# A change to a kernel

A Trainium2 kernel in raw Bass. Each change is traced through the code before it is run; then its result is given, and at the end why.

## The inputs

From the reference program:

~~~python
D_MODEL = 1024
BATCH = 1
SEQ = 1024
DEPTH = 2
CTX_LEN = 256
GRID_W = 64
N_MIXERS = 2
NA_HEADS = 16
NA_HEAD_DIM = D_MODEL // NA_HEADS
NA_WIN_ROWS = 8
NA_WIN_COLS = 16
DIFF_HEADS = 8
DIFF_HEAD_DIM = D_MODEL // (2 * DIFF_HEADS)
ROPE_THETA = 10000.0
Q_BLOCK = 128
N_EXPERTS = 16
N_GROUPS = 4
EXPERTS_PER_GROUP = N_EXPERTS // N_GROUPS
TOP_K = 2
D_EXPERT = 1024
N_MOD = 6
NORM_EPS = 1e-6
N_NA_LAYERS = (DEPTH + 1) // 2
N_DIFF_LAYERS = DEPTH // 2
kernel_name = "hybrid_natten_diffattn_grouped_moe_dit"
_drawn_inputs = setup_inputs
def setup_inputs(seed: int = 0) -> dict:
    key = jax.random.key(seed)
    ks = jax.random.split(key, 19)
    d = D_MODEL
    inv = d ** -0.5
    def normal(k, shape, std):
        return jax.random.normal(k, shape, jnp.float32) * std
    return {
        "x": normal(ks[0], (BATCH, SEQ, d), 1.0),
        "c": normal(ks[1], (BATCH, d), 1.0),
        "ctx": normal(ks[2], (BATCH, CTX_LEN, d), 1.0),
        "c_ctx": normal(ks[3], (d,), 1.0),
        "mod_w": normal(ks[4], (DEPTH, d, N_MOD * d), 0.5 * inv),
        "mod_b": normal(ks[5], (DEPTH, N_MOD * d), 0.02),
        "norm_mix": 1.0 + normal(ks[6], (DEPTH, d), 0.02),
        "norm_ffn": 1.0 + normal(ks[7], (DEPTH, d), 0.02),
        "w_qkv": normal(ks[8], (DEPTH, d, 3 * d), inv),
        "w_o": normal(ks[9], (DEPTH, d, d), inv),
        "na_rpb": normal(ks[10], (N_NA_LAYERS, NA_HEADS, 2 * NA_WIN_ROWS - 1, 2 * NA_WIN_COLS - 1), 0.1),
        "diff_lambda": normal(ks[11], (N_DIFF_LAYERS, 4, DIFF_HEAD_DIM), 0.1),
        "diff_subln": 1.0 + normal(ks[12], (N_DIFF_LAYERS, 2 * DIFF_HEAD_DIM), 0.02),
        "router_w": normal(ks[13], (d, N_EXPERTS), inv),
        "router_b": normal(ks[14], (N_EXPERTS,), 0.01),
        "expert_w_gate": normal(ks[15], (DEPTH, N_EXPERTS, d, D_EXPERT), inv),
        "expert_w_up": normal(ks[16], (DEPTH, N_EXPERTS, d, D_EXPERT), inv),
        "expert_w_down": normal(ks[17], (DEPTH, N_EXPERTS, D_EXPERT, d), D_EXPERT ** -0.5),
        "final_norm": 1.0 + normal(ks[18], (d,), 0.02),
    }
def setup_inputs(seed=0):
    import zlib
    import numpy as np
    out = dict(_drawn_inputs(seed))
    spreads = {}
    factors = {'norm_mix': 3.398, 'na_rpb': 4.908, 'diff_subln': 8.0, 'final_norm': 2.908}
    for name, (base, spread) in spreads.items():
        noise = np.random.default_rng([zlib.crc32(name.encode()), seed]).standard_normal(out[name].shape)
        drawn = base * np.exp(spread * noise) if base else spread * noise
        out[name] = jnp.asarray(drawn.astype(out[name].dtype))
    for name, factor in factors.items():
        out[name] = (out[name] * factor).astype(out[name].dtype)
    return out
~~~

## The kernel

This version passes the check below. Parts that the changes do not touch are left out, as marked.

~~~python
import math
from contextlib import ExitStack
import concourse.bass as bass
import numpy as np
from concourse import mybir
F32 = mybir.dt.float32
I32 = mybir.dt.int32
ACT = mybir.ActivationFunctionType
ALU = mybir.AluOpType
AX = mybir.AxisListType
P = 128
D = 1024
KD = D // P
SEQ, CTX = 1024, 256
LT, CT = SEQ // P, CTX // P
# ... lines 16 to 25 left out
GROUPS = D // P
# ... lines 27 to 111 left out
def build(nc, a):
# ... lines 113 to 134 left out
    with top:
# ... lines 136 to 239 left out
        def normed(l, mode, T, source, hT=None, rw=None, attn=None, wq=None, w_in=None):
            with ExitStack() as c:
# ... lines 242 to 256 left out
                if mode != "final":
# ... lines 258 to 271 left out
                NROWS = 16 if mode == "final" else 32 * streams
# ... lines 273 to 282 left out
                def _(sp):
                    if mode == "final":
# ... lines 285 to 305 left out
                    if mode != "mix":
                        for t in range(T):
                            sp.wait_ge(s_h, t + 1)
                            if mode == "final":
# ... lines 310 to 315 left out
                def _(pe):
# ... lines 317 to 357 left out
                    for u in step_range:
# ... lines 359 to 362 left out
                        elif mode != "final" and at(u, L_TR):
# ... lines 364 to 373 left out
                def _(act):
                    for u in step_range:
# ... lines 376 to 386 left out
                        if mode != "final" and at(u, L_EV):
# ... lines 388 to 405 left out
                def _(dve):
                    if source == "project":
                        dve.wait_ge(wo_in, 16 * (4 + streams))
                    for u in step_range:
# ... lines 410 to 429 left out
                        elif at(u, L_SC):
                            t = u - L_SC
                            if t >= 3:
                                if mode != "final":
# ... lines 434 to 439 left out
                            nc.vector.scalar_tensor_tensor(out=hr[:, t % 3, :], in0=x[:, t, :], scalar=rstd[:, t:t + 1],
                                                           in1=ab[:, 2 * (t >= LT), :], op0=ALU.mult, op1=ALU.mult
                                                           ).then_inc(s_h if mode == "final" else s_sc, 1)
# ... lines 443 to 447 left out
                        if mode != "final" and at(u, L_EV) and on_act(u - L_EV) == 1:
# ... lines 449 to 497 left out
        def neighbourhood(hT, oT, wo_in, wq, w_in):
            with ExitStack() as c:
# ... lines 500 to 527 left out
                s_mm, s_qk, s_v, s_S, s_pre, s_max, s_exp, s_rl, s_nm, s_T, s_pT, s_o, s_oT, s_raw, s_tab = (
# ... lines 529 to 557 left out
                NR = r0[-1]
# ... lines 559 to 564 left out
                def _(sp):
# ... lines 566 to 617 left out
                    for g in range(2 + NPIECE // NS, GROUPS):
# ... lines 619 to 621 left out
                    sp.wait_ge(s_mm, GROUPS * NM)
# ... lines 623 to 625 left out
                def _(pool):
# ... lines 627 to 652 left out
                    with pool.Fori(3, GROUPS) as g:
# ... lines 654 to 656 left out
                def _(pe):
# ... lines 658 to 685 left out
                    def scores(g, par, i):
                        t = order[i]
                        if i == 0:
                            pe.wait_ge(s_qk, g * NQK + NQK)
                        pe.wait_ge(s_pre, g * 2 * NS + 2 * i)
                        ps_ = parts(i)
                        for n, (c0, k0, w) in enumerate(ps_):
                            for h in range(2):
                                m = nc.tensor.matmul(S(h, c0, c0 + w), qT[half(h), par, t * P:(t + 1) * P], kT[half(h), par, k0:k0 + w],
                                                     start=True, stop=True)
                                if n == len(ps_) - 1:
                                    m.then_inc(s_S, 1)
                    def transposes(g, i, first=False):
                        n = len(near_keys(order[i]))
                        for h in range(2):
# ... lines 701 to 703 left out
                            m.then_inc(s_T, 1)
                        if n > 4:
# ... lines 706 to 709 left out
                            m.then_inc(s_T, 1)
                    def values(g, par, i, first):
                        if i == 0:
                            pe.wait_ge(s_v, g * 3 + 3)
                        pe.wait_ge(s_pT, g * NR + r0[i + 1])
# ... lines 715 to 722 left out
                    def modulate(g, i):
                        p = g * NS + i
                        pe.wait_ge(s_pT, g * NR + r0[i + 1] + 1)
# ... lines 726 to 731 left out
                    def group(g, par, first=False, last=False, mod=False):
                        for i in range(NS):
                            values(g, par, i, first)
                            if i + 2 < NS:
                                scores(g, par, i + 2)
                            elif not last:
                                scores(g + 1, 1 - par, i + 2 - NS)
# ... lines 739 to 755 left out
                    scores(0, 0, 0)
                    tiles(ahead_bank[LATE], ahead[LATE], range(2))
                    scores(0, 0, 1)
# ... lines 759 to 763 left out
                    with pe.Fori(1, GROUPS // 2 - 1) as gg:
                        for par in range(2):
                            group(gg * 2 + par, par)
                    group(GROUPS - 2, 0)
                    group(GROUPS - 1, 1, last=True)
                @block.vector
                def _(dve):
# ... lines 771 to 828 left out
                    for g in range(GROUPS):
                        group(g, g % 2, last=g == GROUPS - 1)
                @block.scalar
                def _(act):
# ... lines 833 to 844 left out
                    def take_probs(g, i):
                        n = min(len(near_keys(order[i])), 4)
                        for h in range(2):
                            act.wait_ge(s_T, g * NR + r0[i] + h + 1)
                            nc.scalar.activation(pT[:, h, 0:n * P], PT(h)[:, 0:n * P], ACT.Copy).then_inc(s_pT, 1)
                        if rounds(i) > 2:
                            act.wait_ge(s_T, g * NR + r0[i] + 3)
# ... lines 852 to 871 left out
                    with act.Fori(0, GROUPS // 2 - 1) as gg:
                        for par in range(2):
                            group(gg * 2 + par, par)
                    group(GROUPS - 2, 0)
                    group(GROUPS - 1, 1, last=True)
        def differential(hT, oT, wo_in, wq, w_in):
            with ExitStack() as c:
# ... lines 879 to 887 left out
                maps = lambda g, t: spare if isinstance(g, int) and g == GROUPS - 1 and t % 2 else pr
# ... lines 889 to 902 left out
                s_mm, s_qk, s_v, s_S, s_pre, s_max, s_exp, s_T, s_pT, s_o, s_cf, s_dif, s_on, s_osb, s_oTp, s_oT, s_rop, s_sin, s_cos, s_rot, s_lin, s_lam, s_zero = (
# ... lines 904 to 917 left out
                NR = len(rounds)
# ... lines 919 to 923 left out
                def _(sp):
# ... lines 925 to 929 left out
                    for g in range(1, GROUPS):
# ... lines 931 to 933 left out
                    sp.wait_ge(s_mm, GROUPS * NM)
                    load_output_weights(sp, 1, hT, wo_in)
                @block.gpsimd
                def _(pool):
# ... lines 938 to 942 left out
                    def power(g, t):
                        pool.wait_ge(s_on, g * 4 * LT + 4 * t + 3)
                        nc.gpsimd.tensor_tensor(oss[:, 2:3], oss[:, 1:2], con[:, C_HALF:C_HALF + 1], ALU.pow).then_inc(s_on, 1)
                    def group(g, last):
                        for t in range(LT):
                            if 1 <= t <= NROT and not last:
                                cosine(g + 1, t - 1)
                            power(g, t)
                    for r in range(NROT):
                        cosine(0, r)
                    with pool.Fori(0, GROUPS - 1) as g:
                        group(g, False)
                    group(GROUPS - 1, True)
                @block.tensor
                def _(pe):
                    def some(b, z, ks):
                        kind, c0, w = z
                        for k in ks:
                            m = nc.tensor.matmul(bank(b, 0, w), wq[:, 0 if kind == "q" else 1, k, :], hT[:, k, c0:c0 + w],
                                                 start=k == 0, stop=k == KD - 1)
                        return m
                    def tiles(b, z, which):
                        kind, c0, w = z
                        for t in which:
                            for k in range(KD):
                                m = nc.tensor.matmul(bank(b, t * P, (t + 1) * P), hT[:, k, (c0 + t) * P:(c0 + t + 1) * P],
                                                     wq[:, 2, k, :], start=k == 0, stop=k == KD - 1)
                        return m
                    def project(g, n, part):
                        kind, c0, w = chunks[n]
                        if part == 0:
                            if n in (0, 1, NQK):
                                pe.wait_ge(w_in["qkv".index(kind)], (g + 1) * 16)
                            if n == 0:
                                pe.wait_ge(s_v, g * 3)
                            elif n <= NQK:
                                pe.wait_ge(s_qk, g * NQK + n)
                            else:
                                pe.wait_ge(s_v, g * 3 + n - NQK)
                        if kind == "v":
                            m = tiles(PROJ, chunks[n], range(w // 2) if part == 0 else range(w // 2, w))
                        else:
                            m = some(PROJ, chunks[n], range(KD // 2) if part == 0 else range(KD // 2, KD))
                        if part:
                            m.then_inc(s_mm, 1)
                    def partner(g, r, b):
                        pe.wait_ge(s_qk, g * NQK + r + 1)
                        nc.tensor.matmul(bank(b), con[:, C_PERM:C_PERM + P], rq[:, r % 2, :], start=True, stop=True).then_inc(s_rop, 1)
                    def scores(g, par, t, which, deep=False):
                        for n in which:
                            c0, w = pieces[n]
                            for m in range(2):
                                if n == 2:
                                    pe.wait_ge(s_pre, (g * LT + t) * NC + m + 1)
                                r = slice(m * HD, (m + 1) * HD)
                                if deep and n < 2:
                                    pe.wait_ge(s_pre, (g * LT + t) * NC + m - (3 if n else 1))
                                nc.tensor.matmul(S(m, n), qT[r, par, t * P:(t + 1) * P], kT[r, par, c0:c0 + w], start=True, stop=True).then_inc(s_S, 1)
                    def transposes(g, t, r):
                        if r == 0:
                            pe.wait_ge(s_dif, g * LT + t + 1)
                        i0, i1 = rounds[r]
                        for i in range(i0, i1):
                            mm = nc.tensor.transpose(bank(TB(r), (i - i0) * P, (i - i0 + 1) * P), maps(g, t)[0][:, i * P:(i + 1) * P], ident)
                        mm.then_inc(s_T, 1)
                    def pv(g, par, t, first):
                        pe.wait_ge(s_pT, (g * LT + t + 1) * NR)
                        if not first or t:
                            pe.wait_ge(s_on, (g * LT + t) * 4 - 3)
                        for i in range(NT):
                            mm = nc.tensor.matmul(O, pT[:, i * P:(i + 1) * P], V[:, par, i, :], start=i == 0, stop=i == NT - 1)
                        mm.then_inc(s_o, 1)
                    def out_transpose(g, t):
                        pe.wait_ge(s_osb, g * LT + t + 1)
                        nc.tensor.transpose(OT, osb[:, t % 2, :], ident).then_inc(s_oTp, 1)
                    def group(g, par, first=False, last=False):
                        for t in range(LT):
                            final = last and t == LT - 1
                            nxt = (g, par, t + 1) if t + 1 < LT else (g + 1, 1 - par, 0)
                            if t == LT - 1 and not last:
# ... lines 1023 to 1037 stand in the diff
                            if not last:
                                project(g + 1, t, 0)
                            if 1 <= t <= NROT and not last:
                                pe.wait_ge(s_sin, g * NROT + NROT + t)
                            if t == 0:
                                pe.wait_ge(s_v, g * 3 + 3)
                            pv(g, par, t, first)
                            if not last:
                                project(g + 1, t, 1)
                            if not final:
                                if t or not first:
                                    pe.wait_ge(s_oT, g * LT + t)
                                transposes(nxt[0], nxt[2], 0)
                                transposes(nxt[0], nxt[2], 1)
                    def last_group(g, par):
                        for t in range(LT):
                            if t == 0:
                                scores(g, par, 1, (0, 1))
                            elif t + 2 < LT:
                                scores(g, par, t + 2, (0, 1), deep=True)
                            pe.wait_ge(s_pT, (g * LT + t) * NR + 1)
                            if t:
                                out_transpose(g, t - 1)
                            else:
                                out_transpose(g - 1, LT - 1)
                            transposes(g, t, 2)
                            if t == 0:
                                scores(g, par, 1, (2,))
                                scores(g, par, 2, (0, 1), deep=True)
                                pe.wait_ge(s_v, g * 3 + 3)
                            elif t + 2 < LT:
                                scores(g, par, t + 2, (2,))
                            pv(g, par, t, False)
                            if t == 0:
                                scores(g, par, 2, (2,))
                            if t + 1 < LT:
                                pe.wait_ge(s_oT, g * LT + t)
                                transposes(g, t + 1, 0)
                                transposes(g, t + 1, 1)
                    pe.sem_inc(s_mm, len(EARLY))
                    some(ahead_bank[4], ahead[4], range(KD)).then_inc(s_mm, 1)
                    for r in range(2):
                        partner(0, r, EARLY_BANK[r])
                    pe.wait_ge(w_in[2], 16)
                    tiles(ahead_bank[5], ahead[5], range(4)).then_inc(s_mm, 1)
                    for r in range(2, NROT):
                        partner(0, r, EARLY_BANK[r])
                    tiles(ahead_bank[6], ahead[6], range(2)).then_inc(s_mm, 1)
                    pe.wait_ge(s_rot, NROT)
                    pe.wait_ge(s_qk, NQK)
                    scores(0, 0, 0, (0, 1, 2))
                    tiles(ahead_bank[LATE], ahead[LATE], range(4)).then_inc(s_mm, 1)
                    pe.wait_ge(s_v, 2)
                    transposes(0, 0, 0)
                    transposes(0, 0, 1)
                    group(0, 0, first=True)
                    group(1, 1)
                    with pe.Fori(1, GROUPS // 2 - 1) as gg:
                        for par in range(2):
                            group(gg * 2 + par, par)
                    group(GROUPS - 2, 0)
                    last_group(GROUPS - 1, 1)
                    pe.wait_ge(s_oT, GROUPS * LT - 1)
                    out_transpose(GROUPS - 1, LT - 1)
                @block.scalar
                def _(act):
                    act.wait_ge(s_lam, 2)
                    nc.scalar.activation(lams[:, 2:4], lams[:, 0:2], ACT.Exp).then_inc(s_lam, 1)
                    def take(g, par, n, b):
                        kind, c0, w = chunks[n]
                        act.wait_ge(s_mm, g * NM + n + 1)
                        if n < NROT:
                            if n >= 2:
                                act.wait_ge(s_rot, g * NROT + n - 1)
                            dst = rq[:, n % 2, :]
                        else:
                            dst = kT[:, par, c0:c0 + w]
                        nc.scalar.activation(dst, bank(b, 0, w), ACT.Copy, scale=SCALE if kind == "q" else 1.0).then_inc(s_qk, 1)
                    def exps(g, t):
                        act.wait_ge(s_max, g * LT + t + 1)
                        for m in range(2):
                            nc.scalar.activation(maps(g, t)[m], maps(g, t)[m], ACT.Exp, bias=nmx[:, m:m + 1], accum_out=ls[:, m:m + 1]).then_inc(s_exp, 1)
                    def take_probs(g, t, r):
                        i0, i1 = rounds[r]
                        act.wait_ge(s_T, (g * LT + t) * NR + r + 1)
                        nc.scalar.activation(pT[:, i0 * P:i1 * P], bank(TB(r), 0, (i1 - i0) * P), ACT.Copy).then_inc(s_pT, 1)
                    def outT(g, t):
                        act.wait_ge(s_oTp, g * LT + t + 1)
                        act.wait_ge(s_lam, 6)
                        nc.scalar.activation(oT[:, bass.ds(g * NTOK + t * P, P)], OT, ACT.Copy, scale=gsub[:, 0:1]).then_inc(s_oT, 1)
                    def group(g, par, first=False, last=False):
                        for t in range(LT):
                            take_probs(g, t, 2)
                            if t:
                                outT(g, t - 1)
                            elif not first:
                                outT(g - 1, LT - 1)
                            if last:
                                if t == 0:
                                    exps(g, 1)
                                if t + 2 < LT:
                                    exps(g, t + 2)
                            elif t + 1 < LT:
                                exps(g, t + 1)
                            else:
                                exps(g + 1, 0)
                            if t < NQK and not last:
                                take(g + 1, 1 - par, t, PROJ)
                            for r in range(2):
                                if t + 1 < LT:
                                    take_probs(g, t + 1, r)
                                elif not last:
                                    take_probs(g + 1, 0, r)
                    for n in range(NQK):
                        take(0, 0, n, ahead_bank[n])
                    exps(0, 0)
                    take_probs(0, 0, 0)
                    take_probs(0, 0, 1)
                    group(0, 0, first=True)
                    group(1, 1)
                    with act.Fori(1, GROUPS // 2 - 1) as gg:
                        for par in range(2):
                            group(gg * 2 + par, par)
                    group(GROUPS - 2, 0)
                    group(GROUPS - 1, 1, last=True)
                    outT(GROUPS - 1, LT - 1)
                @block.vector
                def _(dve):
                    dve.wait_ge(s_lin, 48)
                    for n in range(2):
                        nc.vector.tensor_tensor_reduce(out=lamt[:, n, :], in0=lam[:, 2 * n, :], in1=lam[:, 2 * n + 1, :],
                                                       scale=1.0, scalar=0.0, op0=ALU.mult, op1=ALU.add,
                                                       accum_out=lams[:, n:n + 1]).then_inc(s_lam, 1)
                    dve.wait_ge(s_lam, 3)
                    nc.vector.tensor_tensor(lams[:, 4:5], lams[:, 2:3], lams[:, 3:4], ALU.subtract).then_inc(s_lam, 1)
                    dve.wait_ge(s_lam, 4)
                    nc.vector.tensor_scalar(lams[:, 5:6], lams[:, 4:5], LAM_INIT, -1.0, ALU.add, ALU.mult).then_inc(s_lam, 1)
                    nc.vector.tensor_scalar(gsub[:, :], gsub[:, :], 1.0 - LAM_INIT, None, ALU.mult).then_inc(s_lam, 1)
                    dve.wait_ge(s_lam, 6)
                    dve.wait_ge(s_zero, 1)
                    def take_values(g, par, n, b, z=None):
                        kind, t0, w = z or chunks[n]
                        dve.wait_ge(s_mm, g * NM + n + 1)
                        nc.vector.tensor_copy(V[:, par, t0:t0 + w, :], bank(b, 0, w * P).rearrange("p (t n) -> p t n", n=P)).then_inc(s_v, 1)
                    def sine(g, par, r, b):
                        kind, c0, w = chunks[r]
                        dst = (qT if kind == "q" else kT)[:, par, cols(r)]
                        dve.wait_ge(s_rop, g * NROT + r + 1)
                        nc.vector.tensor_tensor(dst, bank(b), trig[:, 1, cols(r)], ALU.mult).then_inc(s_sin, 1)
                    def rotate(g, par, r):
                        kind, c0, w = chunks[r]
                        dst = (qT if kind == "q" else kT)[:, par, cols(r)]
                        dve.wait_ge(s_sin, g * NROT + r + 1)
                        dve.wait_ge(s_cos, g * NROT + r + 1)
                        nc.vector.tensor_tensor(dst, dst, rq[:, r % 2, :], ALU.add).then_inc(s_rot, 1)
                    def maxima(g, t):
# ... lines 1194 to 1199 stand in the diff
                                                               accum_out=mx[:, m, n:n + 1]).then_inc(s_pre, 1)
                        dve.wait_ge(s_pre, at + NC)
                        nc.vector.tensor_reduce(nmx[:, :], mx[:, :, :], AX.X, ALU.max, negate=True).then_inc(s_max, 1)
                    def combine(g, t):
                        n = g * LT + t
                        dve.wait_ge(s_exp, 2 * n + 2)
                        nc.vector.reciprocal(rl[:, t % 2, :], ls[:, :]).then_inc(s_cf, 1)
                        dve.wait_ge(s_cf, 2 * n + 1)
                        nc.vector.scalar_tensor_tensor(out=cf[:, :], in0=ls[:, 0:1], scalar=rl[:, t % 2, 1:2],
                                                       in1=lams[:, 5:6], op0=ALU.mult, op1=ALU.mult).then_inc(s_cf, 1)
                        dve.wait_ge(s_cf, 2 * n + 2)
                        nc.vector.scalar_tensor_tensor(out=maps(g, t)[0], in0=maps(g, t)[1], scalar=cf[:, 0:1], in1=maps(g, t)[0],
                                                       op0=ALU.mult, op1=ALU.add).then_inc(s_dif, 1)
                    def finish(g, t):
                        n = g * LT + t
                        dve.wait_ge(s_o, n + 1)
                        nc.vector.tensor_scalar(oraw[:, t % 2, :], O, rl[:, t % 2, 0:1], None, ALU.mult).then_inc(s_on, 1)
                        dve.wait_ge(s_on, 4 * n + 1)
                        nc.vector.tensor_tensor_reduce(out=osq[:, :], in0=oraw[:, t % 2, :], in1=oraw[:, t % 2, :], scale=1.0,
                                                       scalar=0.0, op0=ALU.mult, op1=ALU.add, accum_out=oss[:, 0:1]).then_inc(s_on, 1)
                        dve.wait_ge(s_on, 4 * n + 2)
                        nc.vector.tensor_scalar(oss[:, 1:2], oss[:, 0:1], 1.0 / P, EPS, ALU.mult, ALU.add).then_inc(s_on, 1)
                    def scale_out(g, t):
                        n = g * LT + t
                        dve.wait_ge(s_on, 4 * n + 4)
                        if n >= 2:
                            dve.wait_ge(s_oTp, n - 1)
                        nc.vector.tensor_scalar(osb[:, t % 2, :], oraw[:, t % 2, :], oss[:, 2:3], None, ALU.mult).then_inc(s_osb, 1)
                    for r in range(NROT):
                        sine(0, 0, r, EARLY_BANK[r])
                        rotate(0, 0, r)
                    for n in range(NQK, LATE):
                        take_values(0, 0, n, ahead_bank[n], ahead[n])
                    maxima(0, 0)
                    combine(0, 0)
                    take_values(0, 0, LATE, ahead_bank[LATE], ahead[LATE])
                    def last_group(g):
                        for t in range(LT):
                            if t == 0:
                                maxima(g, 1)
                            if t + 1 < LT:
                                combine(g, t + 1)
                            if t + 2 < LT:
                                maxima(g, t + 2)
                            finish(g, t)
                            scale_out(g, t)
                    for g in range(GROUPS):
                        last = g == GROUPS - 1
                        if last:
                            last_group(g)
                            break
                        for t in range(LT):
                            if t + 1 < LT:
                                maxima(g, t + 1)
                            elif not last:
                                maxima(g + 1, 0)
                            if 1 <= t <= NROT and not last:
                                sine(g + 1, 1 - g % 2, t - 1, PARTNER)
                            if t + 1 < LT:
                                combine(g, t + 1)
                            elif not last:
                                combine(g + 1, 0)
                            finish(g, t)
                            if 1 <= t <= NROT and not last:
                                rotate(g + 1, 1 - g % 2, t - 1)
                            if NQK <= t < NM and not last:
                                take_values(g + 1, 1 - g % 2, t, PROJ)
                            scale_out(g, t)
        def load_piece(sp, l, ring, p_in, e, q):
            part = lambda n: a[n].rearrange("l e d f -> (l e d) f")[bass.ds((e + l * NE) * D, D), :].rearrange("(k p) f -> p k f", p=P)
            if q < 4:
                sp.dma_start(ring[:, q, :, 0:256], part("expert_w_gate")[:, :, q * 256:(q + 1) * 256]).then_inc(p_in[q], 16)
                sp.dma_start(ring[:, q, :, 256:512], part("expert_w_up")[:, :, q * 256:(q + 1) * 256]).then_inc(p_in[q], 16)
            else:
                sp.dma_start(ring[:, q], part("expert_w_down")[:, :, (q - 4) * HALF:(q - 3) * HALF]).then_inc(p_in[q], 16)
        def experts(l, ring, p_in, token, gate, xg, s_xg):
            FB = D // P
            CM = ROOM_MAX
            F = FIRST[l]
            LASTB = BLOCKS0[l][F]
# ... lines 1280 to 1300 left out
            with ExitStack() as c:
# ... lines 1302 to 1342 left out
                sc, sel, msel, oh1, oh2, ohs, cum, pos, t16 = (r(n, W) for n in (
                    "scores", "sel", "masked", "first", "second", "chosen", "before", "pos", "t16"))
# ... lines 1345 to 2114 left out
~~~

## The check

Each version is built for the chip and then run in the instruction-level simulator with its race detector on. The run must end, and the outputs must be finite and agree with the reference within bounds. A version can fail by a data race, a semaphore race, a deadlock, NaN or inf, wrong values, a read of memory that it has not written, or a refusal by the build. The simulator fills memory that was never written with NaN and refuses most reads of bytes that still belong to an earlier tile.

## Change 1, to the kernel above

~~~diff
--- before.py
+++ after.py
@@ -1023,15 +1023,13 @@
                                 pe.wait_ge(s_rot, g * NROT + 2 * NROT)
                                 pe.wait_ge(s_qk, g * NQK + 2 * NQK)
                             if not final:
-                                scores(*nxt, (0, 1))
+                                scores(*nxt, (0, 1, 2))
                             pe.wait_ge(s_pT, (g * LT + t) * NR + 1)
                             if t:
                                 out_transpose(g, t - 1)
                             elif not first:
                                 out_transpose(g - 1, LT - 1)
                             transposes(g, t, 2)
-                            if not final:
-                                scores(*nxt, (2,))
                             if 1 <= t <= NROT and not last:
                                 pe.wait_ge(s_on, (g * LT + t) * 4 - 3)
                                 partner(g + 1, t - 1, PARTNER)
@@ -1194,6 +1192,8 @@
                         at = (g * LT + t) * NC
                         for n, (c0, w) in enumerate(pieces):
                             for m in range(2):
+                                if n == 2 and m == 0 and g * LT + t and (t == 0 or g < GROUPS - 1):
+                                    dve.wait_ge(s_T, (g * LT + t) * NR)
                                 dve.wait_ge(s_S, at + 2 * n + m + 1)
                                 nc.vector.tensor_tensor_reduce(out=maps(g, t)[m][:, c0:c0 + w], in0=S(m, n), in1=zero[:, 0:1].to_broadcast([P, w]),
                                                                scale=1.0, scalar=NEG, op0=ALU.add, op1=ALU.max,
~~~

### Trace

1. The diff, hunk by hunk.
   - Hunk 1, `group` on TensorE: `scores(*nxt, (0, 1))` becomes `(0, 1, 2)`, and the later `scores(*nxt, (2,))` goes. Piece 2 now precedes `out_transpose` and `transposes(g, t, 2)`. It touches PSUM `S(m, 2)`, reads of `qT`/`kT`, `s_S` and `s_pre`.
   - Hunk 2, `maxima` on VectorE: before piece 2, map 0, a wait `s_T >= (g * LT + t) * NR`, skipped for tile 0 and for t > 0 of the last group. It guards `maps(g, t)`.

2. Counts. `NR = len(rounds)`; ScalarE takes rounds 0, 1 and 2 per tile and `pv` waits `s_pT` at `(n+1)*NR`, so NR is 3. `pieces` and the `S` lambda are left out. `maxima` increments `s_pre` once per piece and map, so NC is 6 for the three pieces that `scores` names. `deep` waits at `NC - 1 + m` of the previous tile for piece 0, which is that tile's piece 2, map m. That fits pieces 0 and 2 sharing a bank per map.

3. Does the earlier piece-2 matmul hit a bank still being read? `scores` keeps `pe.wait_ge(s_pre, (g * LT + t) * NC + m + 1)` for n == 2. For tile 1 these are 7 and 8: piece 0 of map 0, then of map 1, already drained by VectorE. The wait travels with the call, so the same drain precedes the write. The Trainium skill's PSUM page makes a PE write beside another engine's access to one bank and quadrant an error; this completion wait keeps them apart.

4. Are the operands ready? At t = LT-1 with g = 0, `nxt` is (1, 1, 0). The waits `s_rot >= 2 * NROT` and `s_qk >= 2 * NQK` stand before the call. They cover rotated q and k and the context keys that ScalarE copies. Within a group they were met earlier.

5. What did the old place of piece 2 order? For ordinary groups `maps` returns the single `pr`. Tile n+1's maxima write it while `transposes(g, t, 2)` reads `maps(g, t)[0]`, tile n. Formerly piece 2's `s_S` came after that transpose on PE, and the skill's TensorE page says matmuls complete in program order. Now `s_S` gives no such order; is the new wait enough? For tile 1 it is `s_T >= 3`. Each tile's transposes add 1 per round, in order 0, 1, 2, so 3 means tile 0's round 2 has completed. Tile 2 needs 6, tile 56 needs 168. The transpose reads map 0 only, and the wait precedes both maps' piece-2 writes. Pieces 0 and 1 were already issued ahead of round 2, and rounds 0 and 1 precede them on PE. The write-after-read closes at the new line.

6. Last group. `maxima(7, 0)` is called from group 6 and t == 0 admits the wait: 168, correct since tile (6, 7) also uses `pr`. For t >= 1 the wait is skipped. `last_group` is unchanged: tile 1 uses `spare`, and `scores(g, par, 2, (2,))` follows `transposes(g, 0, 2)`, so `s_S` still orders `pr`. For t = 3, `spare` was read by tile 1's transposes, again ahead of that piece-2 score. No missing case.

7. Can the waits cycle? PE at tile 0 issues pieces 0 and 1, then blocks on `s_pre >= 7`. VectorE, after `combine(0, 0)` and `take_values` of LATE (whose matmuls were issued earlier), drains piece 0 to 7 and 8. PE issues piece 2, then waits `s_pT >= 1`, given by `take_probs(0, 0, 0)`, issued by ScalarE before its group. Round 2 follows and raises `s_T` to 3; VectorE continues.

8. Middle trip, t = 3: before reaching `maxima(g, 4)` VectorE must finish `scale_out(g, 2)`. That needs `s_oTp >= n - 1` with n tile 2's number, so the transpose of tile 0, issued in iteration 1. `finish(g, 2)` needs `pv` of tile 2, already issued. `rotate` and `sine` at t = 2 need `partner` of that trip, also issued. `take_values` needs `project`, likewise issued. `out_transpose(g, 2)`, now behind the block, needs only `scale_out(g, 2)`. `sine` at t = 3 follows maxima, and its partner follows the transpose that releases maxima. No cycle. At t = LT-1 the same order holds.

9. Did anything else lean on piece 2's `s_S`? `osb` reuse waits `s_oTp`; `combine` follows `s_exp`, which follows `s_max`, which follows the new wait; the partner bank waits `s_on`. `s_T` has PE as sole incrementer, and tile n+1's rounds need `s_dif` from after these maxima, so no stray increment meets the wait early. VectorE's `g` is a Python integer, so the condition evaluates at build.

10. Weighing. No fault was found. The riskiest access is the piece-2 maximum into `pr` against round 2's transpose, closed by `dve.wait_ge(s_T, (g * LT + t) * NR)`. The left-out bank lambdas are the remaining uncertainty. A pass is the forecast.

Verdict before the run: it passes the check (chance of passing: 93 in 100).

### Result

The version passed the check.

## Why change 1 passed

A near version deadlocked:

~~~text
DeadlockException: Deadlock detected!
simulate(): machine quiescent with 36 timeline(s) still parked — deadlock:
  core 0 I-12461: parked on SemWait { wait: SyncWait { sync_type: semaphore, id: 137, ant_name: Some("df_norm_steps"), wait_mode: sem_ge_imm, wait_value: Some(227), wait_reg: None }, receive_overhead_ns: 35 }
  core 0 I-15152: parked on SemWait { wait: SyncWait { sync_type: semaphore, id: 129, ant_name: Some("df_scores_taken"), wait_mode: sem_ge_imm, wait_value: Some(353), wait_reg: None }, receive_overhead_ns: 29 }
[cut]
~~~

From that version to this one:

~~~diff
--- before.py
+++ after.py
@@ -1193,5 +1193,5 @@
                         for n, (c0, w) in enumerate(pieces):
                             for m in range(2):
-                                if n == 2 and m == 0 and g * LT + t:
+                                if n == 2 and m == 0 and g * LT + t and (t == 0 or g < GROUPS - 1):
                                     dve.wait_ge(s_T, (g * LT + t) * NR)
                                 dve.wait_ge(s_S, at + 2 * n + m + 1)
~~~

The riskiest effect is on `pr`. Hunk 1 issues `scores(*nxt, (0, 1, 2))` before `transposes(g, t, 2)`, so `s_S` no longer orders the piece-2 maximum behind that transpose's read. `dve.wait_ge(s_T, (g * LT + t) * NR)` restores the order: NR is 3, so tile 1 waits 3 and tile 56 waits 168.

The rule, from the code: the wait must rest on a transpose that PE can issue without the waiting maximum. `last_group` breaks that, because its scores run two tiles ahead. Without `(t == 0 or g < GROUPS - 1)`, `maxima(7, 2)` waits `s_T >= 174`, which is tile 57's round 2. On PE, that transpose stands behind the deep `scores(7, 1, 3, (0, 1), deep=True)`, whose first wait is `59 * 6 - 1 = 353`. The increment to 353 is tile 58's piece 2, map 0, the very maximum held back. The message's `df_scores_taken` at 353 is this wait. `df_norm_steps` at 227 is Pool's `power(7, 0)`, waiting for `finish(7, 0)`, which VectorE issues after `maxima(7, 2)`.

The added condition drops the wait there. `last_group` still places `scores(g, par, 2, (2,))` behind `transposes(g, 0, 2)`, so `s_S` protects `pr`.

On a chip. No chip run of this version is shown, and a pass in the simulator leaves that open.

The trace in hindsight. The forecast was right. Steps 5 and 6 decided it: the 3 and 168 of the new wait recount correctly, as does the finding that `last_group` keeps `s_S` as its order. Steps 7 and 8 found no cycle in the ordinary groups, and the run agrees. Step 6 showed that skipping the wait is safe but did not show that keeping it deadlocks. The near version's run adds that, with 174 on `s_T` against 353 on `s_pre`. Step 2 read the bank sharing of pieces 0 and 2 from the `deep` waits, since `S` and `pieces` are left out. The pass settles the doubt about those lambdas for the simulator only.

To carry over. When a moved matmul is replaced by a consumer-side wait on a later PE instruction, check each caller's look-ahead. Where PE waits for that consumer before issuing the awaited instruction, the wait closes a cycle; keeping the old order there, as `last_group` does here, avoids it.
